# Two-layer transformer trunk with three attention branches and gated feed-forward

A Trainium2 kernel in raw Bass, and a series of changes to it. Each change is traced through the code, then its result is given.

The kernel runs two layers over 256 rows of width 1024, with latent, differential and dilated attention whose gated results are merged, followed by a convolved, gated feed-forward. The sync engine streams weight pieces into a ring of three slots; the scalar and vector engines split each into a high and a low part, and the tensor engine multiplies with three passes into banks 0 to 3, or 4 to 7 for `up` pieces. Banks 4 to 7 also hold transposed activations, scores, the transpose bank `T_BANK` and the product bank `O_BANK`. The scalar, vector and tensor engines walk the same list `STEPS`, each inside its own loop over layers. Counting semaphores order the engines, and five of them start at `BASE` = 1, so that their waits carry `BASE` plus the number of finished events.

## The inputs

The reference program's inputs, by name, type and shape:

~~~text
x: float32 [1, 256, 1024]
positions: int32 [1, 256]
attn_pre_norm: float32 [2, 1024]
w_in: float32 [2, 1024, 8736]
mla_q_norm: float32 [2, 384]
mla_w_uq: float32 [2, 384, 768]
mla_kv_norm: float32 [2, 256]
mla_w_ukv: float32 [2, 256, 1024]
diff_lambda: float32 [2, 4, 64]
diff_subln: float32 [2, 128]
w_branch_mla: float32 [2, 512, 1024]
w_branch_dil: float32 [2, 384, 1024]
w_branch_diff: float32 [2, 512, 1024]
w_out: float32 [2, 1024, 1024]
attn_post_norm: float32 [2, 1024]
ffn_pre_norm: float32 [2, 1024]
w_up: float32 [2, 1024, 5632]
ffn_conv: float32 [2, 3, 5632]
w_down: float32 [2, 2816, 1024]
ffn_post_norm: float32 [2, 1024]
~~~

## The kernel

This version passes the check below. Parts that the changes do not touch are left out, as marked.

~~~python
from contextlib import ExitStack
import math
import numpy as np
import concourse.bass as bass
from concourse import mybir
F32 = mybir.dt.float32
F32R = mybir.dt.float32r
BF16 = mybir.dt.bfloat16
I32 = mybir.dt.int32
ALU = mybir.AluOpType
ACT = mybir.ActivationFunctionType
AX = mybir.AxisListType
P = 128
D = 1024
SEQ = 256
DEPTH = 2
NT = SEQ // P
KD = D // P
EPS = 1e-6
MLA_H, NOPE, ROPE, MLA_V = 8, 64, 32, 64
QK_M = NOPE + ROPE
Q_RANK, KV_RANK = 384, 256
MLA_COLS = Q_RANK + KV_RANK + ROPE
HD, ROT = 64, 16
DIL_G, DIL_H = 3, 6
DIFF_H = 4
D_FF = 2816
FT = D_FF // P
GATE0 = 0
MLA0 = 3 * D
DIL0 = MLA0 + MLA_COLS
DIFF0 = DIL0 + DIL_G * 3 * DIL_H * HD
MLA_SCALE = float(QK_M) ** -0.5
SCALE = float(HD) ** -0.5
MASKED = -(2.0 ** 100)
NB = 4
BASE = 1
RING = 3
NU = D_FF // 256
def plan_pieces():
    pieces = []
    for c in range(2):
        pieces += [("mla", c, k, 4, 336) for k in (0, 4)]
    pieces += [("diff", 0, k, 4, 512) for k in (0, 4)]
    pieces += [("uq", c, 0, 3, 384) for c in range(2)]
    pieces += [("ukv", c, 0, 2, 512) for c in range(2)]
    for c in (1, 2):
        pieces += [("diff", c, k, 4, 512) for k in (0, 4)]
    for c in range(9):
        pieces += [("dil", c, k, 4, 384) for k in (0, 4)]
    for c in range(6):
        pieces += [("gate", c, k, 4, 512) for k in (0, 4)]
    pieces += [("bmla", 0, 0, 2, 1024), ("bmla", 0, 2, 2, 1024)]
    pieces += [("bdiff", 0, 0, 2, 1024), ("bdiff", 0, 2, 2, 1024)]
    pieces += [("bdil", 0, 0, 2, 1024), ("bdil", 0, 2, 1, 1024)]
    for c in range(2):
        pieces += [("out", c, k, 4, 512) for k in (0, 4)]
    for u in range(NU + 1):
        if u < NU:
            pieces += [("up", 2 * u, 0, 8, 256), ("up", 2 * u + 1, 0, 8, 256)]
        if u > 0:
            pieces += [("down", u - 1, 0, 2, 1024)]
    return pieces
PIECES = plan_pieces()
NPIECE = len(PIECES)
assert NPIECE % RING == 0
K_TOTAL = {"mla": 8, "diff": 8, "uq": 3, "ukv": 2, "dil": 8, "gate": 8, "bmla": 4, "bdiff": 4, "bdil": 3, "out": 8}
# ... lines 68 to 70 left out
    def w():
        nonlocal n
        s.append(("w", n))
        n += 1
# ... lines 75 to 116 left out
STEPS = plan_steps()
T_ORDER = [x for x in STEPS if x[0] in ("tq", "tp", "td")]
T_OF = {x: n for n, x in enumerate(T_ORDER)}
NTB = len(T_ORDER)
# ... lines 121 to 133 left out
TILES, FIRST_TILE = plan_tiles()
NTILE = len(TILES)
assert NTILE % NB == 0
BY_DVE = ("bmla", "bdiff", "bdil", "out", "down")
def emptied(n):
    who = "dve" if TILES[n][0] in BY_DVE else "act"
    if TILES[n][0] in ("out", "down"):
        while n + 1 < NTILE and TILES[n + 1][0] == TILES[n][0]:
            n += 1
    return who, sum(1 for x in TILES[:n + 1] if (x[0] in BY_DVE) == (who == "dve"))
GROUP_END = {}
# ... lines 145 to 150 left out
NFULL = NTILE - len(GROUP_END)
N_DVE = sum(1 for x in TILES if x[0] in BY_DVE)
N_ACT = NTILE - N_DVE
STAGED = [n for n, (kind, c, h, t) in enumerate(TILES)
          if kind in ("uq", "ukv") or (kind == "diff" and c < 2) or (kind == "dil" and c % 3 < 2)]
STAGE_OF = {n: s for s, n in enumerate(STAGED)}
NSTAGE = len(STAGED)
SRING = 4
TURN_BANKS = {"attn": [(0, 2), (2, 2), (4, 2), (6, 2)], "merged": [(0, 2), (2, 2), (4, 2), (6, 2)],
              "ffn": [(0, 2), (2, 2), (4, 2), (6, 2)], "latent": [(0, 2), (2, 2), (4, 1)]}
TURN_ORDER = ["attn", "latent", "merged", "ffn"]
TURN_BEFORE = {"attn": 0, "latent": 4, "merged": 7, "ffn": 11}
NTURN = 15
NPAR = 3 * FT * 2 + 22 + 1
PRE_A, PRE_F, G_Q, G_KV, G_SUB, LAM = 132, 140, 148, 151, 153, 154
def pieces_2pi():
    out, rest = [], 2 * math.pi
    for _ in range(3):
        e = math.floor(math.log2(rest))
        q = 2.0 ** (e - 7)
        c = math.floor(rest / q) * q
        out.append(c)
        rest -= c
    return out + [float(np.float32(rest))]
def lambda_init(layer):
    return 0.8 - 0.6 * math.exp(-0.3 * layer)
def build_trunk(nc, a, out):
    with ExitStack() as ctx:
        def sb(name, shape, dt=F32, scope=ctx):
            return scope.enter_context(nc.sbuf_tensor(name, shape, dt))
        def sem(name):
            return ctx.enter_context(nc.semaphore(name))
# ... lines 183 to 246 left out
        bank = [ctx.enter_context(nc.psum_tensor(f"bank{i}", [P, 512], F32)) for i in range(8)]
        S_BANK, T_BANK, O_BANK = (bank[4], bank[5]), bank[6], bank[7]
# ... lines 249 to 278 left out
        N_FIRST = 4 + 3 * DEPTH + 5 * DEPTH + 1
        def weight_source(l, kind, c, k0, nk, cols):
            if kind in ("mla", "diff", "dil", "gate"):
                c0 = {"mla": MLA0 + 336 * c, "diff": DIFF0 + 512 * c, "dil": DIL0 + 384 * c, "gate": 512 * c}[kind]
                src = a["w_in"]
            elif kind == "uq":
                src, c0 = a["mla_w_uq"], 384 * c
            elif kind == "ukv":
                src, c0 = a["mla_w_ukv"], 512 * c
            elif kind in ("bmla", "bdil", "bdiff"):
                src, c0 = a["w_branch_" + kind[1:]], 0
            elif kind == "out":
                src, c0 = a["w_out"], 512 * c
            elif kind == "up":
                src, c0 = a["w_up"], (c % 2) * D_FF + 256 * (c // 2)
            else:
                src, c0, k0 = a["w_down"], 0, 2 * c
            view = src.rearrange("l (k p) n -> l p k n", p=P)
            return view[l, :, k0:k0 + nk, c0:c0 + cols]
        def cut(buf, n):
            nk, cols = PIECES[n][3:5]
            return buf[:, n % RING, 0:nk * cols].rearrange("p (k n) -> p k n", k=nk)
        def own_order(cols):
            return cols.rearrange("p (j r) -> p r j", r=4)
        def by_class(cols):
            return cols.rearrange("p (r j) -> p r j", r=4)
        def own_order2(cols):
            return cols.rearrange("p (c j r) -> p c r j", c=2, r=4)
        def by_class2(cols):
            return cols.rearrange("p (c r j) -> p c r j", c=2, r=4)
        def class_rows(dram):
            view = dram[0].rearrange("(j r) d -> r j d", r=4)
            return [(slice(64 * (r % 2), 64 * (r % 2) + 64), r // 2, view[r]) for r in range(4)]
        def wait_tile(eng, l, m):
            if m in GROUP_END:
                eng.wait_ge(piece_used, l * NPIECE + (RING + GROUP_END[m] + 1))
            else:
                eng.wait_ge(tile_full, l * NFULL + (m + 1 - sum(1 for e in GROUP_END if e < m)))
        block = ctx.enter_context(nc.Block())
        @block.sync
        def _(sp):
            for part, t, src in class_rows(a["x"]):
                sp.dma_start(x[part, t, :], src).then_inc(x_landed, 16)
            with sp.Fori(0, DEPTH) as l:
                for n, piece in enumerate(PIECES):
                    sp.wait_ge(lo_done, l * NPIECE + (n + 1))
                    sp.sem_inc(slot_claimed, 1)
                    sp.dma_start(cut(raw, n), weight_source(l, *piece)).then_inc(raw_landed[n % RING], 16)
            sp.wait_ge(x_ready, BASE + 2 * NT * DEPTH)
            for part, t, dst in class_rows(out):
                sp.dma_start(dst, x[part, t, :]).then_inc(out_landed, 16)
            sp.wait_ge(out_landed, 16 * 4)
        @block.gpsimd
        def _(pool):
            positions = a["positions"][0, :].rearrange("(j r) -> j r", r=4)
            for r in range(4):
                h = 64 * (r % 2)
                pool.dma_start(pos_i[h:h + 64, r // 2:r // 2 + 1], positions[:, r:r + 1], allow_slow_non_contiguous=True).then_inc(first_loads, 16)
            for l in range(DEPTH):
                for tap in range(3):
# ... lines 339 to 375 left out
            def rope(view, heads, first, half, t):
                step = 16 // half
                xr = view[:, :, first:first + 2 * half].rearrange("p h (s f) -> p h s f", s=2)
                shape = [P, heads, 2, half]
                c = cosT[:, t, ::step].rearrange("p (a b f) -> p a b f", a=1, b=1).broadcast_to(shape)
                s = sinT[:, t, ::step].rearrange("p (a b f) -> p a b f", a=1, b=1).broadcast_to(shape)
                n = heads * 2 * half
                ca = rope_a[:, 0:n].rearrange("p (h s f) -> p h s f", h=heads, s=2)
                sa = rope_b[:, 0:n].rearrange("p (h s f) -> p h s f", h=heads, s=2)
                nc.gpsimd.tensor_tensor(ca, xr, c, ALU.mult)
                nc.gpsimd.tensor_tensor(sa, xr, s, ALU.mult)
                pool.drain()
                nc.gpsimd.tensor_tensor(xr[:, :, 0, :], ca[:, :, 0, :], sa[:, :, 1, :], ALU.subtract)
                return nc.gpsimd.tensor_tensor(xr[:, :, 1, :], ca[:, :, 1, :], sa[:, :, 0, :], ALU.add)
# ... lines 390 to 407 left out
                    elif kind == "diff":
                        rope(st.rearrange("p (h w) -> p h w", h=8), 8, 0, 8, t).then_inc(roped, 1)
                    else:
                        rope(st[:, 0:384].rearrange("p (h w) -> p h w", h=6), 6, 0, 8, t).then_inc(roped, 1)
        @block.scalar
        def _(act):
            act.sem_inc(t_emptied, BASE)
            act.wait_ge(angles, 1)
            nc.scalar.activation(sinT[:], ang[:], ACT.Sin)
            nc.scalar.activation(cosT[:], turns[:], ACT.Sin).then_inc(tables, 1)
            act.wait_ge(lam_sums, 1)
            nc.scalar.activation(lam_exp[:], lam_sum[:], ACT.Exp).then_inc(lam_exps, 1)
            act.wait_ge(setup_done, 1)
            def split_hi(l, n):
                nk, cols = PIECES[n][3:5]
                act.wait_ge(raw_landed[n % RING], (l * (NPIECE // RING) + (n // RING + 1)) * 16)
                act.wait_ge(piece_used, l * NPIECE + (n + 1))
                nc.scalar.activation(w_hi[:, n % RING, 0:nk * cols], raw[:, n % RING, 0:nk * cols], ACT.Copy).then_inc(hi_done, 1)
            def empty_tile(l, n):
# ... lines 427 to 429 left out
                if n in STAGE_OF:
                    s = STAGE_OF[n]
                    if s >= SRING:
                        act.wait_ge(t_full, l * NTB + (T_OF[("tq", s - SRING)] + 1))
                    dst = stage[:, s % SRING, :]
                    if kind == "uq" or kind == "dil":
# ... lines 436 to 451 left out
            def empty_t(l, key):
                n = T_OF[key]
                what, i = key
                act.wait_ge(t_full, l * NTB + (n + 1))
                if what == "tq":
                    kind, c, h, t = TILES[STAGED[i]]
                    rows = slice(t * P, (t + 1) * P)
                    if kind == "uq" or kind == "ukv":
                        dst = (mla_qT if kind == "uq" else mla_kT)[0:QK_M, 4 * c:4 * c + 4, rows]
                        nc.scalar.activation(dst, T_BANK[0:QK_M, :].rearrange("p (h q) -> p h q", h=4), ACT.Copy,
                                             scale=MLA_SCALE if kind == "uq" else 1.0).then_inc(t_emptied, 1)
                    elif kind == "diff":
                        dst = (diff_qT if c == 0 else diff_kT)[:, :, rows]
                        nc.scalar.activation(dst, T_BANK[:].rearrange("p (h q) -> p h q", h=4), ACT.Copy,
                                             scale=SCALE if c == 0 else 1.0).then_inc(t_emptied, 1)
                    else:
                        dst = (dil_qT if c % 3 == 0 else dil_kT)[:, :, c // 3, rows]
                        nc.scalar.activation(dst, T_BANK[:, 0:384].rearrange("p (h q) -> p h q", h=3), ACT.Copy,
                                             scale=SCALE if c % 3 == 0 else 1.0).then_inc(t_emptied, 1)
                elif what == "tp":
                    g, qt = i // 2, i % 2
                    if g >= 2:
                        act.wait_ge(o_full, l * 14 + (g - 1))
                    if 8 <= i < 16:
                        nc.scalar.activation(probsT[:, g % 2, 0:2, :].rearrange("p k (t q) -> p t k q", t=2),
                                             T_BANK[:].rearrange("p (t k q) -> p t k q", t=2, k=2), ACT.Copy).then_inc(t_emptied, 1)
                    else:
                        nc.scalar.activation(probsT[:, g % 2, :, qt * P:qt * P + P], T_BANK[:].rearrange("p (b q) -> p b q", b=4),
                                             ACT.Copy).then_inc(t_emptied, 1)
                else:
                    nc.scalar.activation(diff_o[:, i, :], T_BANK[:], ACT.Copy, scale=par[:, G_SUB:G_SUB + 1]).then_inc(t_emptied, 1)
                    act.wait_ge(t_emptied, BASE + l * NTB + (n + 1))
                    nc.scalar.activation(diff_oT[:, 0, :, i * P:i * P + P], diff_o[:, i, :].rearrange("p (h q) -> p h q", h=4),
                                         ACT.Copy).then_inc(diff_hi, 1)
            def empty_turn(l, what):
                for b, (k0, nk) in enumerate(TURN_BANKS[what]):
                    m = TURN_BEFORE[what] + b
                    act.wait_ge(turn_full, l * NTURN + (m + 1))
                    src = bank[4 + b]
                    if what == "merged":
                        last = nc.scalar.activation(hT_hi[:, k0:k0 + 2, :], src[:].rearrange("p (k q) -> p k q", k=2), ACT.Copy, scale=0.5)
                    else:
                        dst = latT_hi if what == "latent" else hT_hi
                        g0 = {"attn": PRE_A, "ffn": PRE_F, "latent": G_Q}[what]
                        for k in range(nk):
                            col, from_bank = dst[:, k0 + k, :], src[:, k * SEQ:(k + 1) * SEQ]
                            if what == "ffn":
                                col, from_bank = own_order(col), by_class(from_bank)
                            last = nc.scalar.activation(col, from_bank, ACT.Copy,
                                                        scale=par[:, g0 + k0 + k:g0 + k0 + k + 1])
                    last.then_inc(turn_hi, 1)
            def pre(l, which):
                for t in range(NT):
                    if which == 0:
                        if t == 0:
                            act.wait_ge(x_landed, 16 * 4)
                        if t == 0:
                            act.wait_ge(x_ready, BASE + l * (2 * NT))
                            act.dma_start(post_gain[:], a["attn_post_norm"][l, :].partition_broadcast(P)).then_inc(gain_landed, 16)
                        act.wait_ge(par_ready, l + 1)
                    else:
                        act.wait_ge(x_ready, BASE + l * (2 * NT) + (t + 1))
                        if t == NT - 1:
                            act.dma_start(post_gain[:], a["ffn_post_norm"][l, :].partition_broadcast(P)).then_inc(gain_landed, 16)
                    nc.scalar.activation(xn[:, t, :], x[:, t, :], ACT.Square, scale=1.0 / 32, accum_out=ss[:, t:t + 1]).then_inc(squares, 1)
                for t in range(NT):
                    act.wait_ge(rstd_done, l * (2 * NT) + (which * NT + t + 1))
                    nc.scalar.activation(xn[:, t, :], x[:, t, :], ACT.Copy, scale=rstd_x[:, t:t + 1]).then_inc(xn_done, 1)
# ... lines 520 to 527 left out
            with act.Fori(0, DEPTH) as l:
# ... lines 529 to 531 left out
                for step in STEPS:
# ... lines 533 to 547 left out
                    elif what == "score":
# ... lines 549 to 552 left out
                        elif i >= 2:
                            act.wait_ge(t_full, l * NTB + (T_OF[("tp", i - 2)] + 1))
                        b = i % 2
                        if i < 16:
# ... lines 557 to 574 left out
                    elif what == "w":
# ... lines 576 to 579 left out
                        if kind == "up":
                            u, b = c // 2, c % 2
                            act.wait_ge(piece_used, l * NPIECE + (RING + n + 1))
                            if u >= 2:
                                act.wait_ge(g_lo_done, l * NU + (u - 1))
                            for j in range(2):
                                ch = 22 * b + 2 * u + j
                                last = nc.scalar.activation(conv[:, u % 2, b, j * SEQ:(j + 1) * SEQ],
                                                            bank[4 + c % 4][:, j * SEQ:(j + 1) * SEQ], ACT.Copy,
                                                            scale=par[:, 44 + ch:45 + ch])
                            last.then_inc(conv_mid, 1)
                            if c % 2 == 1:
                                act.wait_ge(conv_done, BASE + l * 2 * NU + c)
                                nc.scalar.activation(conv[:, u % 2, 0, :], conv[:, u % 2, 0, :], ACT.Gelu_apprx_tanh).then_inc(gelu_done, 1)
                                act.wait_ge(g_ready, l * NU + (u + 1))
                                if u >= 2:
                                    act.wait_ge(piece_used, l * NPIECE + (RING + PIECES.index(("down", u - 2, 0, 2, 1024)) + 1))
                                nc.scalar.activation(by_class2(g_hi[:, u % 2, :]), own_order2(conv[:, u % 2, 1, :]), ACT.Copy).then_inc(g_hi_done, 1)
                        elif kind != "down" and k0 + nk == K_TOTAL[kind] and kind not in BY_DVE:
                            f = first_of(n)
                            for m in range(f, f + tiles_of(n)):
                                empty_tile(l, m)
        @block.vector
        def _(dve):
            V = nc.vector
            def newton(k, ms):
# ... lines 606 to 611 left out
                for _ in range(4):
# ... lines 613 to 616 left out
                        dve.drain()
                        V.tensor_tensor(t, t, h, ALU.mult)
                    dve.drain()
                    V.scalar_tensor_tensor(out=y, in0=t, scalar=1.5, in1=y, op0=ALU.add, op1=ALU.mult)
                    dve.drain()
            V.sem_inc(lo_done, RING)
            for started in (x_ready, tile_emptied_dve, conv_done, o_emptied):
                V.sem_inc(started, BASE)
            dve.wait_ge(first_loads, 16 * N_FIRST)
            dve.wait_ge(freqs, 16)
            V.tensor_copy(pos_f[:], pos_i[:])
            dve.drain()
            shape = [P, NT, 16]
            V.tensor_tensor(ang[:], pos_f[:].rearrange("p (a o) -> p a o", o=1).broadcast_to(shape),
# ... lines 631 to 648 left out
            dve.drain()
            V.tensor_scalar(turns[:], turns[:], math.pi / 2, None, ALU.add).then_inc(angles, 1)
            V.tensor_tensor(lam_prod[:], lam_rows[:, :, 0:4:2, :], lam_rows[:, :, 1:4:2, :], ALU.mult)
            dve.drain()
            V.tensor_reduce(lam_sum[:], lam_prod[:], AX.X, ALU.add).then_inc(lam_sums, 1)
            dve.wait_ge(consts, 1)
            V.tensor_scalar(iot[:], iot[:], 3, None, ALU.bitwise_and)
# ... lines 656 to 663 left out
            for l in range(DEPTH):
                V.tensor_copy(par_all[:, l, 0:132], bank[6][:, 132 * l:132 * l + 132])
                V.tensor_copy(par_all[:, l, 132:154], bank[6][:, 264 + 22 * l:264 + 22 * l + 22])
            dve.drain()
            dve.wait_ge(lam_exps, 1)
            for l in range(DEPTH):
                V.tensor_scalar(par_all[:, l, G_SUB:G_SUB + 1], par_all[:, l, G_SUB:G_SUB + 1], 1.0 - lambda_init(l), None, ALU.mult)
                V.tensor_scalar(par_all[:, l, LAM:LAM + 1], lam_exp[:, l, 1:2], lam_exp[:, l, 0:1], -lambda_init(l), ALU.subtract, ALU.add)
            dve.drain().then_inc(setup_done, 1)
            def split_lo(l, n):
                nk, cols = PIECES[n][3:5]
                s = slice(0, nk * cols)
                dve.wait_ge(hi_done, l * NPIECE + (n + 1))
                V.tensor_tensor(w_lo[:, n % RING, s], raw[:, n % RING, s], w_hi[:, n % RING, s].bitcast(F32), ALU.subtract).then_inc(lo_done, 1)
            def empty_turn(l, what):
                for b, (k0, nk) in enumerate(TURN_BANKS[what]):
                    m = TURN_BEFORE[what] + b
                    dve.wait_ge(turn_hi, l * NTURN + (m + 1))
                    src = bank[4 + b]
                    if what == "merged":
                        last = V.scalar_tensor_tensor(out=hT_lo[:, k0:k0 + 2, :], in0=src[:].rearrange("p (k q) -> p k q", k=2), scalar=0.5,
                                                      in1=hT_hi[:, k0:k0 + 2, :].bitcast(F32), op0=ALU.mult, op1=ALU.subtract)
                    else:
                        hi, lo = (latT_hi, latT_lo) if what == "latent" else (hT_hi, hT_lo)
                        g0 = {"attn": PRE_A, "ffn": PRE_F, "latent": G_Q}[what]
                        for k in range(nk):
                            lo_k, hi_k, from_bank = lo[:, k0 + k, :], hi[:, k0 + k, :].bitcast(F32), src[:, k * SEQ:(k + 1) * SEQ]
                            if what == "ffn":
                                lo_k, hi_k, from_bank = own_order(lo_k), own_order(hi_k), by_class(from_bank)
                            last = V.scalar_tensor_tensor(out=lo_k, in0=from_bank, scalar=par[:, g0 + k0 + k:g0 + k0 + k + 1],
                                                          in1=hi_k, op0=ALU.mult, op1=ALU.subtract)
                    last.then_inc(turn_emptied, 1)
            def negmax_of(l, i):
                b = i % 2
                dve.wait_ge(score_full, l * 28 + (i + 1))
                if i < 16:
                    V.tensor_reduce(negmax[:, 2 * b:2 * b + 2], S_BANK[b][:].rearrange("p (h k) -> p h k", h=2), AX.X, ALU.max,
                                    negate=True).then_inc(max_done, 1)
                else:
                    V.tensor_reduce(negmax[:, 2 * b:2 * b + 1], S_BANK[b][:], AX.X, ALU.max, negate=True).then_inc(max_done, 1)
            def normalise(l, i):
                b = i % 2
                dve.wait_ge(exp_done, l * 28 + (i + 1))
                w = 2 if i < 16 else 1
                V.reciprocal(rinv[:, 2 * b:2 * b + w], rowsum[:, 2 * b:2 * b + w])
                dve.drain()
                if i < 8:
                    for h in range(2):
                        s = slice(h * SEQ, (h + 1) * SEQ)
                        last = V.tensor_scalar(probs[:, b, s], probs[:, b, s], rinv[:, 2 * b + h:2 * b + h + 1], None, ALU.mult)
                elif i < 16 and b == 0:
                    for t in range(NT):
                        s = slice(t * SEQ, (t + 1) * SEQ)
                        last = V.tensor_scalar(probs[:, 0, s], probs[:, 0, s], rinv[:, t:t + 1], None, ALU.mult)
                elif i < 16:
                    V.tensor_scalar(rinv[:, 2:4], rinv[:, 2:4], par[:, LAM:LAM + 1], None, ALU.mult)
                    dve.drain()
                    for t in range(NT):
                        s = slice(t * SEQ, (t + 1) * SEQ)
                        last = V.scalar_tensor_tensor(out=probs[:, 1, s], in0=probs[:, 1, s], scalar=rinv[:, 2 + t:3 + t],
                                                      in1=probs[:, 0, s], op0=ALU.mult, op1=ALU.add)
                else:
                    last = V.tensor_scalar(probs[:, b, :], probs[:, b, :], rinv[:, 2 * b:2 * b + 1], None, ALU.mult)
                last.then_inc(probs_ready, 1)
            def empty_o(l, g):
                if g < 4:
                    dve.wait_ge(o_hi, l * 7 + (g + 1))
                    V.tensor_tensor(mla_oT[:, g, 1, :], O_BANK[:, 0:SEQ], mla_oT[:, g, 0, :].bitcast(F32), ALU.subtract).then_inc(o_emptied, 1)
                elif g < 8:
                    dve.wait_ge(o_full, l * 14 + (g + 1))
                    h = g - 4
                    V.tensor_copy(diff_o[:, :, h * P:(h + 1) * P], O_BANK[:, 0:SEQ].rearrange("p (t d) -> p t d", t=2)).then_inc(o_emptied, 1)
                elif g % 2 == 1:
                    pair = (g - 8) // 2
                    dve.wait_ge(o_hi, l * 7 + (5 + pair))
                    V.tensor_tensor(dil_oT[:, pair, 1, :], O_BANK[:, 0:SEQ], dil_oT[:, pair, 0, :].bitcast(F32), ALU.subtract).then_inc(o_emptied, 1)
                if g == 7:
                    dve.drain()
# ... lines 742 to 753 left out
            def head_squares(t):
                return stage[:, t, :]
# ... lines 756 to 762 left out
            def post(l, which):
                first = NTILE - 4 if which else NTILE - 8
                dve.wait_ge(gain_landed, (l * 2 + (which + 1)) * 16)
                for t in range(NT):
# ... lines 767 to 770 left out
                    for h in range(2):
                        s = slice(h * 512, h * 512 + 512)
                        V.scalar_tensor_tensor(out=post_tmp(which, t)[:, s], in0=bank[2 * h + t][:], scalar=y_c[:, 0:1], in1=post_gain[:, s],
                                               op0=ALU.mult, op1=ALU.mult).then_inc(tile_emptied_dve, 1)
                    dve.drain()
                    V.tensor_tensor(x[:, t, :], x[:, t, :], post_tmp(which, t), ALU.add).then_inc(x_ready, 1)
            def post_tmp(which, t):
                return square_ffn[:] if which else merged[:, t, :]
            with dve.Fori(0, DEPTH) as l:
                dve.drain()
                V.tensor_copy(par[:], par_all[:, l, :]).then_inc(par_ready, 1)
                dve.drain()
                done_pre = 0
                for step in STEPS:
# ... lines 785 to 808 left out
                    elif what == "td":
                        t = step[1]
                        dve.wait_ge(diff_hi, l * 2 + (t + 1))
                        V.tensor_tensor(diff_oT[:, 1, :, t * P:t * P + P], diff_o[:, t, :].rearrange("p (h q) -> p h q", h=4),
                                        diff_oT[:, 0, :, t * P:t * P + P].bitcast(F32), ALU.subtract).then_inc(diff_lo, 1)
                    elif what == "post":
                        post(l, 1 if step[1] == "ffn" else 0)
                    elif what == "w":
# ... lines 817 to 820 left out
                        if kind in ("bmla", "bdiff", "bdil") and k0 + nk == K_TOTAL[kind]:
                            f = first_of(n)
                            for m in range(f, f + 4):
# ... lines 824 to 827 left out
                                if kind == "bmla":
                                    V.scalar_tensor_tensor(out=merged[:, t, s], in0=gates[:, t, g0:g0 + 512], scalar=1.0, in1=bank[m % NB][:],
                                                           op0=ALU.add, op1=ALU.mult).then_inc(tile_emptied_dve, 1)
                                else:
                                    gs = gates[:, t, g0:g0 + 512]
                                    V.scalar_tensor_tensor(out=gs, in0=gs, scalar=1.0, in1=bank[m % NB][:],
                                                           op0=ALU.add, op1=ALU.mult).then_inc(tile_emptied_dve, 1)
                                    dve.drain()
                                    last = V.tensor_tensor(merged[:, t, s], merged[:, t, s], gs, ALU.add)
                                    if kind == "bdil":
                                        last.then_inc(merged_ready, 1)
                        elif kind == "up":
                            u, b = c // 2, c % 2
                            dve.wait_ge(conv_mid, l * 2 * NU + (c + 1))
                            for j in range(2):
                                ch = 22 * b + 2 * u + j
# ... lines 844 to 848 left out
                            for j in range(2):
                                ch = 22 * b + 2 * u + j
                                o = j * SEQ
                                last = V.scalar_tensor_tensor(out=cv[:, o:o + SEQ - 1], in0=src[:, o + 1:o + SEQ], scalar=par[:, 88 + ch:89 + ch],
                                                              in1=cv[:, o:o + SEQ - 1], op0=ALU.mult, op1=ALU.add)
                            last.then_inc(conv_done, 1)
                            if c % 2 == 1:
                                dve.drain()
                                dve.wait_ge(gelu_done, l * NU + (u + 1))
                                V.tensor_tensor(conv[:, u % 2, 1, :], conv[:, u % 2, 1, :], conv[:, u % 2, 0, :], ALU.mult).then_inc(g_ready, 1)
                                dve.wait_ge(g_hi_done, l * NU + (u + 1))
                                V.tensor_tensor(by_class2(g_lo[:, u % 2, :]), own_order2(conv[:, u % 2, 1, :]),
                                                by_class2(g_hi[:, u % 2, :].bitcast(F32)), ALU.subtract).then_inc(g_lo_done, 1)
        @block.tensor
        def _(pe):
            PE = nc.tensor
# ... lines 865 to 871 left out
            def passes(dst, lhs, rhs_hi, rhs_lo, start, stop):
                PE.matmul(dst, lhs[1], rhs_hi, start=start, stop=False)
                PE.matmul(dst, lhs[0], rhs_lo, start=False, stop=False)
                return PE.matmul(dst, lhs[0], rhs_hi, start=False, stop=stop)
            def rows(hi, lo, k, t):
                return hi[:, k, t * P:(t + 1) * P], lo[:, k, t * P:(t + 1) * P]
            def lhs_of(kind, c, k, t):
# ... lines 879 to 881 left out
                    return rows(latT_hi, latT_lo, k, t)
                if kind == "ukv":
                    return rows(latT_hi, latT_lo, 3 + k, t)
                if kind == "bmla":
                    return mla_oT[:, k, 0, t * P:(t + 1) * P], mla_oT[:, k, 1, t * P:(t + 1) * P]
                if kind == "bmla" or kind == "bdil":
                    pe.wait_ge(o_emptied, BASE + l * 11 + (4 if kind == "bmla" else 11))
                if kind == "bdiff":
                    return diff_oT[:, 0, k, t * P:(t + 1) * P], diff_oT[:, 1, k, t * P:(t + 1) * P]
                if kind == "bdil":
                    return dil_oT[:, k, 0, t * P:(t + 1) * P], dil_oT[:, k, 1, t * P:(t + 1) * P]
                u = c
                return g_hi[:, u % 2, k * SEQ + t * P:k * SEQ + t * P + P], g_lo[:, u % 2, k * SEQ + t * P:k * SEQ + t * P + P]
            def wait_turned(l, kind, c, k):
                what = {"mla": "attn", "uq": "latent", "ukv": "latent", "out": "merged", "up": "ffn"}.get(kind)
                if what is None or c != 0:
                    return
                kk = k + 3 if kind == "ukv" else k
                pe.wait_ge(turn_emptied, l * NTURN + (TURN_BEFORE[what] + kk // 2 + 1))
            def use_piece(l, n):
                kind, c, k0, nk, cols = PIECES[n]
                hi, lo = cut(w_hi, n), cut(w_lo, n)
                pe.wait_ge(lo_done, l * NPIECE + (n + 1 + RING))
                if kind == "up":
                    u, b = c // 2, c % 2
                    if c >= 4:
                        pe.wait_ge(conv_done, BASE + l * 2 * NU + (c - 3))
                    for j in range(2):
                        for k in range(8):
                            if j == 0:
                                wait_turned(l, kind, c, k)
                            last = passes(bank[4 + c % 4][:, j * SEQ:(j + 1) * SEQ],
                                          (hi[:, k, j * P:(j + 1) * P], lo[:, k, j * P:(j + 1) * P]),
# ... lines 915 to 919 left out
                if kind == "down":
                    f = NTILE - 4
                    pe.wait_ge(g_lo_done, l * NU + (c + 1))
                    start, stop = c == 0, c == NU - 1
                else:
                    f = first_of(n)
                    start, stop = k0 == 0, k0 + nk == K_TOTAL[kind]
                if kind == "bmla" or kind == "bdil":
                    pe.wait_ge(o_emptied, BASE + l * 11 + (4 if kind == "bmla" else 11))
                if kind == "bdiff":
                    pe.wait_ge(diff_lo, l * 2 + 2)
                for h in range(halves):
                    for t in range(NT):
                        m = f + 2 * h + t
                        if start:
                            if m >= NB:
                                who, count = emptied(m - NB)
                                if who == "act":
                                    pe.wait_ge(tile_emptied_act, l * N_ACT + count)
                                else:
                                    pe.wait_ge(tile_emptied_dve, BASE + l * N_DVE + count)
                            else:
                                pe.wait_ge(tile_emptied_dve, BASE + l * N_DVE + 0)
                        for k in range(nk):
                            kk = k if kind == "down" else k0 + k
                            if h == 0 and t == 0:
                                wait_turned(l, kind, c, kk)
                            last = passes(bank[m % NB][:, 0:width], lhs_of(kind, c, kk, t),
                                          hi[:, k, h * 512:h * 512 + width], lo[:, k, h * 512:h * 512 + width],
# ... lines 949 to 952 left out
            def turn(l, what):
                before = TURN_BEFORE[what]
                for b, (k0, nk) in enumerate(TURN_BANKS[what]):
                    for k in range(nk):
                        for t in range(NT):
                            if b == 0 and k == 0:
# ... lines 959 to 962 left out
                                elif what == "latent":
                                    pe.wait_ge(lat_normed, l + 1)
                                else:
                                    pe.wait_ge(merged_ready, l * 4 + 4)
                                if t == 0:
                                    if what == "attn":
                                        pe.wait_ge(conv_done, BASE + l * 2 * NU)
                                    else:
                                        pe.wait_ge(turn_emptied, l * NTURN + before)
                                    if what == "merged":
                                        pe.wait_ge(o_emptied, BASE + l * 11 + 11)
                                        pe.wait_ge(t_emptied, BASE + l * NTB + NTB)
                            if what == "latent":
                                src = mla_seq[:, t, (k0 + k) * P:(k0 + k + 1) * P]
                            else:
                                src = (merged if what == "merged" else xn)[:, t, (k0 + k) * P:(k0 + k + 1) * P]
                            last = PE.transpose(bank[4 + b][:, k * SEQ + t * P:k * SEQ + t * P + P], src, ident[:])
                    last.then_inc(turn_full, 1)
            def wait_t(l, key):
                n = T_OF[key]
                pe.wait_ge(t_emptied, BASE + l * NTB + n)
                if key == ("tq", 0):
                    pe.wait_ge(turn_emptied, l * NTURN + 7)
            def scores(l, i):
                b = S_BANK[i % 2]
                qt = i % 2
                q = slice(qt * P, qt * P + P)
                if i >= 2:
                    pe.wait_ge(exp_done, l * 28 + (i - 1))
                if i < 8:
                    pair = i // 2
                    for h in range(2):
                        last = PE.matmul(b[:, h * SEQ:(h + 1) * SEQ], mla_qT[0:QK_M, 2 * pair + h, q], mla_kT[0:QK_M, 2 * pair + h, :], start=True, stop=True)
                elif i < 16:
                    head, m = i // 2 - 4, i % 2
                    r = slice(64 * m, 64 * m + 64)
                    for t in range(NT):
                        last = PE.matmul(b[:, t * SEQ:(t + 1) * SEQ], diff_qT[r, head, t * P:(t + 1) * P], diff_kT[r, head, :], start=True, stop=True)
                else:
                    head = i // 2 - 8
                    r = slice(64 * (head % 2), 64 * (head % 2) + 64)
                    PE.matmul(b[:], ident_b[:], mask[:, qt, :], start=True, stop=False, skip_group_check=True)
                    PE.matmul(b[:, 0:SEQ], dil_qT[r, head // 2, 0, q], dil_kT[r, head // 2, 0, :], start=False, stop=True, skip_group_check=True)
                    for g in (1, 2):
                        last = PE.matmul(b[:, P + g * P:2 * P + g * P], dil_qT[r, head // 2, g, q], dil_kT[r, head // 2, g, q],
                                         start=False, stop=True, skip_group_check=True)
                last.then_inc(score_full, 1)
            def products(l, g):
                pt = probsT[:, g % 2, :, :]
                pe.wait_ge(t_emptied, BASE + l * NTB + (T_OF[("tp", 2 * g + 1)] + 1))
                done = g if g <= 8 else 8 + (g - 8) // 2
                if g == 0:
                    pe.wait_ge(turn_emptied, l * NTURN + 7)
                pe.wait_ge(o_emptied, BASE + l * 11 + done)
                if g < 4:
                    for h in range(2):
                        for kt in range(2):
                            last = PE.matmul(O_BANK[64 * h:64 * h + 64, 0:SEQ], v_mla[:, kt, 2 * g + h, :], pt[:, 2 * h + kt, :],
                                             start=kt == 0, stop=kt == 1)
                elif g < 8:
                    h = g - 4
                    for t in range(NT):
                        for kt in range(2):
                            last = PE.matmul(O_BANK[:, t * P:t * P + P], pt[:, kt, t * P:t * P + P], v_diff[:, kt, h * P:(h + 1) * P],
                                             start=kt == 0, stop=kt == 1)
                else:
                    head = g - 8
                    o = 64 * (head % 2)
                    vs = slice(head * HD, head * HD + HD)
                    for kt in range(2):
                        PE.matmul(O_BANK[o:o + 64, 0:SEQ], v_dil[:, kt, 0, vs], pt[:, kt, :], start=kt == 0, stop=False, skip_group_check=True)
                    for dg in (1, 2):
                        for t in range(NT):
                            last = PE.matmul(O_BANK[o:o + 64, t * P:t * P + P], v_dil[:, t, dg, vs], pt[:, 1 + dg, t * P:t * P + P],
                                             start=False, stop=dg == 2, skip_group_check=True)
                last.then_inc(o_full, 1)
            with pe.Fori(0, DEPTH) as l:
                for step in STEPS:
# ... lines 1041 to 1060 left out
                                last = PE.transpose(T_BANK[:, h * P:(h + 1) * P], st[:, h * P:(h + 1) * P], ident[:])
                        last.then_inc(t_full, 1)
                    elif what == "tp":
                        i = step[1]
                        wait_t(l, step)
                        pe.wait_ge(probs_ready, l * 28 + (i + 1))
                        for b in range(4):
                            last = PE.transpose(T_BANK[:, b * P:(b + 1) * P], probs[:, i % 2, b * P:(b + 1) * P], ident[:])
                        last.then_inc(t_full, 1)
                    elif what == "td":
                        t = step[1]
                        wait_t(l, step)
                        pe.wait_ge(diff_rows, l * 2 + (t + 1))
# ... lines 1074 to 1076 left out
def first_of(n):
    kind, c = PIECES[n][0:2]
    while n not in FIRST_TILE or PIECES[n][0:2] != (kind, c):
        n -= 1
    return FIRST_TILE[n]
def tiles_of(n):
    return 4 if PIECES[n][4] == 1024 else 2
_INS = ['x', 'positions', 'attn_pre_norm', 'w_in', 'mla_q_norm', 'mla_w_uq', 'mla_kv_norm', 'mla_w_ukv', 'diff_lambda',
        'diff_subln', 'w_branch_mla', 'w_branch_dil', 'w_branch_diff', 'w_out', 'attn_post_norm', 'ffn_pre_norm', 'w_up',
        'ffn_conv', 'w_down', 'ffn_post_norm']
def kernel(**inputs):
# ... lines 1088 to 1091 left out
    for name in _INS:
        v = np.ascontiguousarray(inputs[name])
        arrays[f"in_{name}_dram"] = v
        args[name] = nc.dram_tensor(f"in_{name}_dram", v.shape, mybir.dt.from_np(v.dtype), kind="ExternalInput").ap()
    out = nc.dram_tensor("out_dram", (1, SEQ, D), F32, kind="ExternalOutput").ap()
# ... lines 1097 to 1100 left out
~~~

## The check

Each version is built for the chip and then run in the instruction-level simulator with its race detector on. The run must end, and the outputs must be finite and agree with the reference within bounds. A version can fail by a data race (a PSUM bank conflict among them), a semaphore race, a deadlock, NaN or inf, wrong values, a read of memory that it has not written, or a refusal by the build. The simulator fills memory that was never written with NaN and refuses most reads of bytes that still belong to an earlier tile.

## Change 1, to the kernel above

~~~diff
--- before.py
+++ after.py
@@ -994,10 +994,10 @@
                     for h in range(2):
                         last = PE.matmul(b[:, h * SEQ:(h + 1) * SEQ], mla_qT[0:QK_M, 2 * pair + h, q], mla_kT[0:QK_M, 2 * pair + h, :], start=True, stop=True)
                 elif i < 16:
-                    head, m = i // 2 - 4, i % 2
-                    r = slice(64 * m, 64 * m + 64)
-                    for t in range(NT):
-                        last = PE.matmul(b[:, t * SEQ:(t + 1) * SEQ], diff_qT[r, head, t * P:(t + 1) * P], diff_kT[r, head, :], start=True, stop=True)
+                    head = i // 2 - 4
+                    for m in range(2):
+                        r = slice(64 * m, 64 * m + 64)
+                        last = PE.matmul(b[:, m * SEQ:(m + 1) * SEQ], diff_qT[r, head, q], diff_kT[r, head, :], start=True, stop=True)
                 else:
                     head = i // 2 - 8
                     r = slice(64 * (head % 2), 64 * (head % 2) + 64)
@@ -1009,11 +1009,11 @@
                 last.then_inc(score_full, 1)
             def products(l, g):
                 pt = probsT[:, g % 2, :, :]
-                pe.wait_ge(t_emptied, BASE + l * NTB + (T_OF[("tp", 2 * g + 1)] + 1))
+                pe.wait_ge(t_emptied, l * NTB + (T_OF[("tp", 2 * g + 1)] + 1))
                 done = g if g <= 8 else 8 + (g - 8) // 2
                 if g == 0:
                     pe.wait_ge(turn_emptied, l * NTURN + 7)
-                pe.wait_ge(o_emptied, BASE + l * 11 + done)
+                pe.wait_ge(o_emptied, l * 11 + done)
                 if g < 4:
                     for h in range(2):
                         for kt in range(2):
@@ -1064,7 +1064,7 @@
                         i = step[1]
                         wait_t(l, step)
                         pe.wait_ge(probs_ready, l * 28 + (i + 1))
-                        for b in range(4):
+                        for b in range(2 if 8 <= i < 16 else 4):
                             last = PE.transpose(T_BANK[:, b * P:(b + 1) * P], probs[:, i % 2, b * P:(b + 1) * P], ident[:])
                         last.then_inc(t_full, 1)
                     elif what == "td":
~~~

The change makes `scores` put both differential maps of one query tile in a bank, transposes two blocks instead of four for those steps, and drops `BASE` from two waits in `products`. Two things are to be checked: whether `normalise` and `empty_t` read the halves of `probs` and `T_BANK` as now written, and whether the lowered waits still order `products` after the writes of `probsT` and the emptying of `O_BANK`.

For i from 8 to 15, `scores` now fills a bank with maps 0 and 1 of query tile i % 2. `normalise` still treats the halves as two query tiles and, in the odd step, adds `LAM` times `probs[:, 1, s]` to `probs[:, 0, s]`, which joins different query tiles. `empty_t` still copies all 512 columns of `T_BANK`, of which those steps transpose 256. This makes wrong values.

`act.sem_inc(t_emptied, BASE)` starts `t_emptied` at 1, and each `empty_t` adds 1. Before ("tp", 1) is emptied in layer 0 it stands at T_OF[("tp", 1)] + 1, the very count that `products` now asks for at g = 0. `wait_t` demanded that count before the transposes, so this wait lets the matmuls follow at once and read 256 columns of each block of `probsT`. The scalar engine has yet to write columns 128 to 255, and for g below 2 its copy waits only on `t_full`. That read and write are unordered, a data race during the run. The `o_emptied` wait is also one short, first at g = 1, later in the queue.

Verdict: it fails with a data race.

Result: the version failed with a data race.

~~~text
RaceCondition: Single-core race (core 0)
WRITE(probsT) without proper synchronization with prior op READ(probsT) which is PE instruction #475, but this WRITE is only synchronized with PE instructions through #470.
Prior Instruction I-4875 :  PE Matmult out=[dt.float32@bank7_set+32768:[[512, 64], [1, 256]]] in=[dt.float32@probsT_set+512:[[2048, 128], [1, 256]], dt.float32@v_mla_set+64:[[1024, 128], [1, 64]]] start_tensor_calc=True stop_tensor_calc=False tile_size=(128, 64) tile_position=(0, 64) 
Current Instruction I-1543 : ACT Activation wait:S[t_full]>=R[Activation_tmp_1540] out=[dt.float32@probsT_set+128:[[2048, 128], [256, 4], [1, 128]]] in=[dt.float32@bank6_set:[[512, 128], [1, 512]], 0, 1, 0] func=ActivationFunctionType.Copy  update:S[t_emptied]++1
~~~

## Change 2, to the kernel above

This one passes the check and is taken as given; some later changes start from it.

~~~diff
--- before.py
+++ after.py
@@ -905,7 +905,7 @@
                 if kind == "up":
                     u, b = c // 2, c % 2
                     if c >= 4:
-                        pe.wait_ge(conv_done, BASE + l * 2 * NU + (c - 3))
+                        pe.wait_ge(conv_done, l * 2 * NU + (c - 3))
                     for j in range(2):
                         for k in range(8):
                             if j == 0:
@@ -925,7 +925,7 @@
                     f = first_of(n)
                     start, stop = k0 == 0, k0 + nk == K_TOTAL[kind]
                 if kind == "bmla" or kind == "bdil":
-                    pe.wait_ge(o_emptied, BASE + l * 11 + (4 if kind == "bmla" else 11))
+                    pe.wait_ge(o_emptied, l * 11 + (4 if kind == "bmla" else 11))
                 if kind == "bdiff":
                     pe.wait_ge(diff_lo, l * 2 + 2)
                 for h in range(halves):
~~~

## Change 3, on top of change 2

~~~diff
--- before.py
+++ after.py
@@ -324,7 +324,7 @@
                     sp.wait_ge(lo_done, l * NPIECE + (n + 1))
                     sp.sem_inc(slot_claimed, 1)
                     sp.dma_start(cut(raw, n), weight_source(l, *piece)).then_inc(raw_landed[n % RING], 16)
-            sp.wait_ge(x_ready, BASE + 2 * NT * DEPTH)
+            sp.wait_ge(x_ready, 2 * NT * DEPTH)
             for part, t, dst in class_rows(out):
                 sp.dma_start(dst, x[part, t, :]).then_inc(out_landed, 16)
             sp.wait_ge(out_landed, 16 * 4)
@@ -411,7 +411,6 @@
                         rope(st[:, 0:384].rearrange("p (h w) -> p h w", h=6), 6, 0, 8, t).then_inc(roped, 1)
         @block.scalar
         def _(act):
-            act.sem_inc(t_emptied, BASE)
             act.wait_ge(angles, 1)
             nc.scalar.activation(sinT[:], ang[:], ACT.Sin)
             nc.scalar.activation(cosT[:], turns[:], ACT.Sin).then_inc(tables, 1)
@@ -480,7 +479,7 @@
                                              ACT.Copy).then_inc(t_emptied, 1)
                 else:
                     nc.scalar.activation(diff_o[:, i, :], T_BANK[:], ACT.Copy, scale=par[:, G_SUB:G_SUB + 1]).then_inc(t_emptied, 1)
-                    act.wait_ge(t_emptied, BASE + l * NTB + (n + 1))
+                    act.wait_ge(t_emptied, l * NTB + (n + 1))
                     nc.scalar.activation(diff_oT[:, 0, :, i * P:i * P + P], diff_o[:, i, :].rearrange("p (h q) -> p h q", h=4),
                                          ACT.Copy).then_inc(diff_hi, 1)
             def empty_turn(l, what):
@@ -506,11 +505,11 @@
                         if t == 0:
                             act.wait_ge(x_landed, 16 * 4)
                         if t == 0:
-                            act.wait_ge(x_ready, BASE + l * (2 * NT))
+                            act.wait_ge(x_ready, l * (2 * NT))
                             act.dma_start(post_gain[:], a["attn_post_norm"][l, :].partition_broadcast(P)).then_inc(gain_landed, 16)
                         act.wait_ge(par_ready, l + 1)
                     else:
-                        act.wait_ge(x_ready, BASE + l * (2 * NT) + (t + 1))
+                        act.wait_ge(x_ready, l * (2 * NT) + (t + 1))
                         if t == NT - 1:
                             act.dma_start(post_gain[:], a["ffn_post_norm"][l, :].partition_broadcast(P)).then_inc(gain_landed, 16)
                     nc.scalar.activation(xn[:, t, :], x[:, t, :], ACT.Square, scale=1.0 / 32, accum_out=ss[:, t:t + 1]).then_inc(squares, 1)
@@ -589,7 +588,7 @@
                                                             scale=par[:, 44 + ch:45 + ch])
                             last.then_inc(conv_mid, 1)
                             if c % 2 == 1:
-                                act.wait_ge(conv_done, BASE + l * 2 * NU + c)
+                                act.wait_ge(conv_done, l * 2 * NU + c)
                                 nc.scalar.activation(conv[:, u % 2, 0, :], conv[:, u % 2, 0, :], ACT.Gelu_apprx_tanh).then_inc(gelu_done, 1)
                                 act.wait_ge(g_ready, l * NU + (u + 1))
                                 if u >= 2:
@@ -620,8 +619,6 @@
                     V.scalar_tensor_tensor(out=y, in0=t, scalar=1.5, in1=y, op0=ALU.add, op1=ALU.mult)
                     dve.drain()
             V.sem_inc(lo_done, RING)
-            for started in (x_ready, tile_emptied_dve, conv_done, o_emptied):
-                V.sem_inc(started, BASE)
             dve.wait_ge(first_loads, 16 * N_FIRST)
             dve.wait_ge(freqs, 16)
             V.tensor_copy(pos_f[:], pos_i[:])
@@ -885,7 +882,7 @@
                 if kind == "bmla":
                     return mla_oT[:, k, 0, t * P:(t + 1) * P], mla_oT[:, k, 1, t * P:(t + 1) * P]
                 if kind == "bmla" or kind == "bdil":
-                    pe.wait_ge(o_emptied, BASE + l * 11 + (4 if kind == "bmla" else 11))
+                    pe.wait_ge(o_emptied, l * 11 + (4 if kind == "bmla" else 11))
                 if kind == "bdiff":
                     return diff_oT[:, 0, k, t * P:(t + 1) * P], diff_oT[:, 1, k, t * P:(t + 1) * P]
                 if kind == "bdil":
@@ -937,9 +934,9 @@
                                 if who == "act":
                                     pe.wait_ge(tile_emptied_act, l * N_ACT + count)
                                 else:
-                                    pe.wait_ge(tile_emptied_dve, BASE + l * N_DVE + count)
+                                    pe.wait_ge(tile_emptied_dve, l * N_DVE + count)
                             else:
-                                pe.wait_ge(tile_emptied_dve, BASE + l * N_DVE + 0)
+                                pe.wait_ge(tile_emptied_dve, l * N_DVE + 0)
                         for k in range(nk):
                             kk = k if kind == "down" else k0 + k
                             if h == 0 and t == 0:
@@ -966,12 +963,12 @@
                                     pe.wait_ge(merged_ready, l * 4 + 4)
                                 if t == 0:
                                     if what == "attn":
-                                        pe.wait_ge(conv_done, BASE + l * 2 * NU)
+                                        pe.wait_ge(conv_done, l * 2 * NU)
                                     else:
                                         pe.wait_ge(turn_emptied, l * NTURN + before)
                                     if what == "merged":
-                                        pe.wait_ge(o_emptied, BASE + l * 11 + 11)
-                                        pe.wait_ge(t_emptied, BASE + l * NTB + NTB)
+                                        pe.wait_ge(o_emptied, l * 11 + 11)
+                                        pe.wait_ge(t_emptied, l * NTB + NTB)
                             if what == "latent":
                                 src = mla_seq[:, t, (k0 + k) * P:(k0 + k + 1) * P]
                             else:
@@ -980,7 +977,7 @@
                     last.then_inc(turn_full, 1)
             def wait_t(l, key):
                 n = T_OF[key]
-                pe.wait_ge(t_emptied, BASE + l * NTB + n)
+                pe.wait_ge(t_emptied, l * NTB + n)
                 if key == ("tq", 0):
                     pe.wait_ge(turn_emptied, l * NTURN + 7)
             def scores(l, i):
@@ -1009,11 +1006,11 @@
                 last.then_inc(score_full, 1)
             def products(l, g):
                 pt = probsT[:, g % 2, :, :]
-                pe.wait_ge(t_emptied, BASE + l * NTB + (T_OF[("tp", 2 * g + 1)] + 1))
+                pe.wait_ge(t_emptied, l * NTB + (T_OF[("tp", 2 * g + 1)] + 1))
                 done = g if g <= 8 else 8 + (g - 8) // 2
                 if g == 0:
                     pe.wait_ge(turn_emptied, l * NTURN + 7)
-                pe.wait_ge(o_emptied, BASE + l * 11 + done)
+                pe.wait_ge(o_emptied, l * 11 + done)
                 if g < 4:
                     for h in range(2):
                         for kt in range(2):
~~~

The change removes the initial increments by `BASE` of five semaphores and takes `BASE` out of the waits on them. Two things are to be checked: whether every wait on `x_ready`, `tile_emptied_dve`, `conv_done`, `o_emptied` and `t_emptied` now names a count reached exactly when its data is ready, and whether the waits that become zero in the first layer guard nothing that must already have happened.

Per layer, `o_emptied` gains 11: one for each g below 8 and one each for g = 9, 11, 13. `conv_done` gains 22, `x_ready` 4, `t_emptied` NTB, and `tile_emptied_dve` 20: 12 from the branches and 8 from the two `post` calls. Counting from zero, `products` asks for `done`, the emptyings of `O_BANK` before g. `up` piece c asks for c - 3, so convolutions 0 to c - 4 have ended, and c - 4 is the previous user of `bank[4 + c % 4]`. `wait_t` asks for n, every earlier transpose copied out. `bmla` and `bdil` ask for 4 and 11, and the final store for 8. Each count names the last event needed.

In layer 0 the waits `l * (2 * NT)`, `l * 2 * NU`, `l * N_DVE + 0`, `wait_t` at n = 0 and the `o_emptied` wait of `products` at g = 0 become zero; they look back to an earlier layer. The removed increments stood ahead of `dve.wait_ge(first_loads, 16 * N_FIRST)` and `act.wait_ge(angles, 1)`, so reaching them proved no data work. `x` has `x_landed` at 64, and the first uses of `T_BANK` and `O_BANK` have `turn_emptied` at 7.

Verdict: it passes the check.

Result: the version passed the check.

## Change 4, on top of change 2

~~~diff
--- before.py
+++ after.py
@@ -711,17 +711,12 @@
                     for h in range(2):
                         s = slice(h * SEQ, (h + 1) * SEQ)
                         last = V.tensor_scalar(probs[:, b, s], probs[:, b, s], rinv[:, 2 * b + h:2 * b + h + 1], None, ALU.mult)
-                elif i < 16 and b == 0:
-                    for t in range(NT):
-                        s = slice(t * SEQ, (t + 1) * SEQ)
-                        last = V.tensor_scalar(probs[:, 0, s], probs[:, 0, s], rinv[:, t:t + 1], None, ALU.mult)
                 elif i < 16:
-                    V.tensor_scalar(rinv[:, 2:4], rinv[:, 2:4], par[:, LAM:LAM + 1], None, ALU.mult)
+                    V.tensor_scalar(probs[:, b, SEQ:512], probs[:, b, SEQ:512], rinv[:, 2 * b + 1:2 * b + 2], par[:, LAM:LAM + 1],
+                                    ALU.mult, ALU.mult)
                     dve.drain()
-                    for t in range(NT):
-                        s = slice(t * SEQ, (t + 1) * SEQ)
-                        last = V.scalar_tensor_tensor(out=probs[:, 1, s], in0=probs[:, 1, s], scalar=rinv[:, 2 + t:3 + t],
-                                                      in1=probs[:, 0, s], op0=ALU.mult, op1=ALU.add)
+                    last = V.scalar_tensor_tensor(out=probs[:, b, 0:SEQ], in0=probs[:, b, 0:SEQ], scalar=rinv[:, 2 * b:2 * b + 1],
+                                                  in1=probs[:, b, SEQ:512], op0=ALU.mult, op1=ALU.subtract)
                 else:
                     last = V.tensor_scalar(probs[:, b, :], probs[:, b, :], rinv[:, 2 * b:2 * b + 1], None, ALU.mult)
                 last.then_inc(probs_ready, 1)
@@ -885,7 +880,7 @@
                 if kind == "bmla":
                     return mla_oT[:, k, 0, t * P:(t + 1) * P], mla_oT[:, k, 1, t * P:(t + 1) * P]
                 if kind == "bmla" or kind == "bdil":
-                    pe.wait_ge(o_emptied, BASE + l * 11 + (4 if kind == "bmla" else 11))
+                    pe.wait_ge(o_emptied, l * 11 + (4 if kind == "bmla" else 11))
                 if kind == "bdiff":
                     return diff_oT[:, 0, k, t * P:(t + 1) * P], diff_oT[:, 1, k, t * P:(t + 1) * P]
                 if kind == "bdil":
@@ -925,7 +920,7 @@
                     f = first_of(n)
                     start, stop = k0 == 0, k0 + nk == K_TOTAL[kind]
                 if kind == "bmla" or kind == "bdil":
-                    pe.wait_ge(o_emptied, l * 11 + (4 if kind == "bmla" else 11))
+                    pe.wait_ge(o_emptied, BASE + l * 11 + (4 if kind == "bmla" else 11))
                 if kind == "bdiff":
                     pe.wait_ge(diff_lo, l * 2 + 2)
                 for h in range(halves):
~~~

The change makes `normalise` combine the two halves of `probs[:, b, :]` by a subtraction in each differential step, and swaps which of two `o_emptied` waits carries `BASE`. Two things are to be checked: whether `scores` and `empty_t` treat those halves as the two maps of one query tile and their difference, and whether the sign of the `LAM` column of `par` suits `ALU.subtract`.

In `scores`, a step i from 8 to 15 takes `head, m = i // 2 - 4, i % 2` and loops over t, writing query tile t of map m into half t of the bank. One step therefore holds one map and both query tiles. The new `normalise` multiplies half 1 by its reciprocal and `LAM`, then combines half 0 with it, so query tile 0 is mixed with query tile 1 of the same map. `empty_t` reads `T_BANK` as "p (t k q)", again two tiles, and only the odd step of a head writes `probsT[:, g % 2, 0:2, :]`. The even step is never transposed, and map 0 never reaches `products`.

`LAM` is set to `lam_exp[:, l, 1:2]` minus `lam_exp[:, l, 0:1]` minus `lambda_init(l)`, that is, minus lambda. Half 1 becomes -lambda times its softmax, and `op1=ALU.subtract` turns that into an addition in half 0. This second fault sits in the same instruction as the first. For every differential head, tile 0 uses P + lambda * P' of map 1 and tile 1 uses -lambda * P', so the output values are wrong.

Verdict: it gives wrong values.

Result: the version gave wrong values.

~~~text
output 0 (1, 256, 1024): relative error 9.213e-01 (under 2e-2 is asked for); farthest at (0, 24, 721): -17.146284103393555 for 8.988822937011719
~~~

## Change 5, on top of change 3

~~~diff
--- before.py
+++ after.py
@@ -34,7 +34,6 @@
 SCALE = float(HD) ** -0.5
 MASKED = -(2.0 ** 100)
 NB = 4
-BASE = 1
 RING = 3
 NU = D_FF // 256
 def plan_pieces():
@@ -665,7 +664,7 @@
             dve.wait_ge(lam_exps, 1)
             for l in range(DEPTH):
                 V.tensor_scalar(par_all[:, l, G_SUB:G_SUB + 1], par_all[:, l, G_SUB:G_SUB + 1], 1.0 - lambda_init(l), None, ALU.mult)
-                V.tensor_scalar(par_all[:, l, LAM:LAM + 1], lam_exp[:, l, 1:2], lam_exp[:, l, 0:1], -lambda_init(l), ALU.subtract, ALU.add)
+                V.tensor_scalar(par_all[:, l, LAM:LAM + 1], lam_exp[:, l, 0:1], lam_exp[:, l, 1:2], lambda_init(l), ALU.subtract, ALU.add)
             dve.drain().then_inc(setup_done, 1)
             def split_lo(l, n):
                 nk, cols = PIECES[n][3:5]
~~~

The change deletes the definition of `BASE` and rewrites the setup of the `LAM` column with its two exponentials exchanged and `lambda_init(l)` added instead of subtracted. Two things are to be checked: whether no line executed while the kernel is built still names `BASE`, and whether the sign of `LAM` in `par_all` agrees with how `normalise` combines the two maps in `probs`.

In the version it starts from, the printed waits on the five semaphores read like `pe.wait_ge(t_emptied, l * NTB + n)` and `sp.wait_ge(x_ready, 2 * NT * DEPTH)`, and the `sem_inc` lines that added `BASE` are gone. The printed lines leave the definition without a user, so deleting it moves no count.

The old setup line computed `lam_exp[:, l, 1:2]` minus `lam_exp[:, l, 0:1]` plus `-lambda_init(l)`, which is minus lambda. The new one computes the first exponential minus the second plus `lambda_init(l)`, which is plus lambda; the constant is 0.2 in layer 0 and about 0.36 in layer 1. `normalise` is unchanged: in the odd step it multiplies `rinv[:, 2:4]` by `par[:, LAM:LAM + 1]` and then applies `op0=ALU.mult, op1=ALU.add` with `in1=probs[:, 0, s]`. The combined map is now P0 + lambda * P1, where the difference P0 - lambda * P1 is wanted.

Each row sums to 1 + lambda instead of 1 - lambda. P0 and P1 weight the keys differently, so this is no mere change of scale. All four differential heads of both layers carry it, and the output values are wrong.

Verdict: it gives wrong values.

Result: the version gave wrong values.

~~~text
output 0 (1, 256, 1024): relative error 1.063e+00 (under 2e-2 is asked for); farthest at (0, 217, 751): -14.861225128173828 for 13.200077056884766
~~~
